# A change to a kernel

A Trainium2 kernel in Tile for eight cores. Each change is traced through the code before it is run; then its result is given, and at the end why.

## The inputs

From the reference program:

~~~python
D_MODEL = 1024
BATCH = 1
SEQ = 1024
DEPTH = 2
CTX_LEN = 256
GRID_W = 64
ROPE_THETA = 10000.0
NORM_EPS = 1e-6
RET_HEADS = 4
RET_DK = 32
RET_DV = 64
RET_CHUNK = 128
RET_WIDTH = RET_HEADS * RET_DV
MLA_HEADS = 8
MLA_Q_RANK = 384
MLA_KV_RANK = 256
MLA_NOPE = 64
MLA_ROPE = 32
MLA_DV = 64
MLA_SCALE = (MLA_NOPE + MLA_ROPE) ** -0.5
ATTN_BLOCK = 128
MLA_WIDTH = MLA_HEADS * MLA_DV
POOL_WINDOWS = (2, 4, 8, 16)
POOL_GROUP = 64
POOL_WIDTH = 4 * POOL_GROUP
MIX_WIDTH = RET_WIDTH + MLA_WIDTH + POOL_WIDTH
IN_SECTIONS = (RET_HEADS * RET_DK, RET_HEADS * RET_DK, RET_WIDTH, RET_WIDTH,
               MLA_Q_RANK, MLA_KV_RANK, MLA_ROPE, POOL_WIDTH)
IN_WIDTH = 2 * RET_HEADS * RET_DK + 2 * RET_WIDTH + MLA_Q_RANK + MLA_KV_RANK + MLA_ROPE + POOL_WIDTH
D_FF = 2816
CONV_WIDTH = 3
kernel_name = 'hybrid_ret_mla_pool_prefix_dit'
~~~

The reference program's inputs, by name, type and shape, before any split over the cores:

~~~text
x: bfloat16 [1, 1024, 1024]
c: bfloat16 [1, 1024]
ctx: bfloat16 [1, 256, 1024]
c_ctx: bfloat16 [1024]
w_mod: bfloat16 [2, 1024, 6144]
b_mod: bfloat16 [2, 6144]
norm1_g: bfloat16 [2, 1024]
w_in: bfloat16 [2, 1024, 1696]
ret_decay_f: bfloat16 [2, 4]
ret_decay_b: bfloat16 [2, 4]
mla_q_norm_g: bfloat16 [2, 384]
w_uq: bfloat16 [2, 384, 768]
mla_kv_norm_g: bfloat16 [2, 256]
w_ukv: bfloat16 [2, 256, 1024]
pool_w: bfloat16 [2, 4, 64, 64]
pool_scale: bfloat16 [2, 256]
w_out: bfloat16 [2, 1024, 1024]
norm2_g: bfloat16 [2, 1024]
w_up: bfloat16 [2, 1024, 5632]
conv_w: bfloat16 [2, 3, 5632]
conv_b: bfloat16 [2, 5632]
w_down: bfloat16 [2, 2816, 1024]
final_norm_g: bfloat16 [1024]
~~~

## The kernel

This version passes the check below. Parts that the changes do not touch are left out, as marked.

~~~python
import numpy as np
import ml_dtypes
import concourse.bass as bass
from concourse import mybir
from concourse.bass import ds
from concourse.libnrt import PhysicalAddress, get_dma_mask_from_physical, logical_to_physical_core_id
BF = mybir.dt.bfloat16
F32 = mybir.dt.float32
ALU = mybir.AluOpType
ACT = mybir.ActivationFunctionType
AX = mybir.AxisListType
GROUPS = [list(range(8))]
R8 = ("core_a", "core_b", "hbm")
P = 128
# ... lines 15 to 18 left out
NT = 160
# ... lines 20 to 43 left out
def _tables():
# ... lines 45 to 55 left out
    for r in range(8):
# ... lines 57 to 60 left out
        hc = np.zeros((8, 16, 4, 32), np.float32)
        if r > 0:
            h[r - 1, 8:] = bl[:, 128 * r - 8:128 * r, sl].transpose(1, 0, 2)
            hc[r - 1, 8:] = bc[:, 32 * r - 8:32 * r, sc].transpose(1, 0, 2)
        if r < 7:
            h[r + 1, :8] = bl[:, 128 * r + 128:128 * r + 136, sl].transpose(1, 0, 2)
            hc[r + 1, :8] = bc[:, 32 * r + 32:32 * r + 40, sc].transpose(1, 0, 2)
        pb[r, :, 512:1024] = h.reshape(P, 512)
        pb[r, :, 1152:1280] = hc.reshape(P, 128)
# ... lines 70 to 112 left out
def kernel(tc, ins, outs):
    nc = tc.nc
    out = outs[0]
    V, A, G, T, S = nc.vector, nc.scalar, nc.gpsimd, nc.tensor, nc.sync
# ... lines 117 to 120 left out
    sb = tc.sbuf_pool(name="sb", bufs=1)
    wp = tc.sbuf_pool(name="wp", bufs=NB)
    ps = tc.tile_pool(name="ps", bufs=8, space=bass.MemoryType.PSUM)
    with sb as sb, wp as wp, ps as ps:
        def after(inst, first, sync=False):
            first = getattr(first, "ins", first)
            kind = mybir.DependencyClass.Sync if sync else mybir.DependencyClass.NoSync
            tc.add_manual_dep(inst.ins, first.name, mybir.DependencyInfo(kind, mybir.DependencyReason.DATA), reason="order")
        def tl(shape, dt, name, bufs=None):
            return sb.tile(shape, dt, name=name, tag=name, bufs=bufs or 1)
# ... lines 131 to 141 stand in the diff
        S.dma_start(out=st0[8:16, :], in_=ins["c_ctx"].rearrange("(a f) -> a f", f=128))
        cb = tl([P, 1584], BF, "cb")
        G.dma_start(out=cb[:, 0:128], in_=cb_d[:, 0:128])
        cf = tl([P, 556], F32, "cf")
        G.dma_start(out=cf[:], in_=cf_d[:])
# ... lines 147 to 153 left out
        A.dma_start(out=xin[:], in_=ins["x"][0])
        A.dma_start(out=xcin[:], in_=ins["ctx"][0])
# ... lines 156 to 158 left out
        def stage(key, ap, per, eng):
            n = ap.shape[0]
# ... lines 161 to 163 left out
            while done < n:
# ... lines 165 to 167 left out
                if eng is S:
                    after(d_, streamed[-1])
# ... lines 170 to 173 left out
        stage("bm", rows2(ins["b_mod"]), 48, G)
        stage("n1", rows2(ins["norm1_g"]), 8, G)
        pf = tl([P, 128], F32, "pf")
        G.dma_start(out=pf[:], in_=pf_d[ds(pid, 1)].rearrange("o p f -> p (o f)"))
        stage("kn", rows2(ins["mla_kv_norm_g"]), 2, G)
        stage("qn", rows2(ins["mla_q_norm_g"]), 3, G)
        stage("pl", rows2(ins["pool_scale"]), 2, G)
# ... lines 181 to 190 left out
        def wdma(dst, src):
            i = S.dma_start(out=dst, in_=src)
            streamed.append(i)
            if len(streamed) > AHEAD:
                after(i, streamed[-1 - AHEAD], True)
            while gate:
                after(i, gate.pop(), True)
        def wdma2(dst, src):
            wdma(dst[:, 0:4], src[:, 0:4])
            wdma(dst[:, 4:8], src[:, 4:8])
        def wtile():
            return wp.tile([P, 8, 512], BF, name="w", tag="w", bufs=NB)
# ... lines 203 to 248 left out
        def load_ffn(l):
# ... lines 250 to 257 left out
            dns = []
# ... lines 259 to 266 left out
        ident = cb[:, 0:128]
# ... lines 268 to 270 left out
        ones = tl([P, 3, 128], BF, "ones")
# ... lines 272 to 289 left out
        modT = [tl([P, 48, 2], F32, f"modT{l}") for l in range(2)]
# ... lines 291 to 300 left out
        def gather(dst, src, pat, stream=None):
            with tc.collective(replica_groups=GROUPS, shared_outs=[dst], sems=1) as c:
                inc = c.remote_dma_broadcast_einops(dst, src, remote_sem=c.sems[0], repeat=pat)
                gate.append(c.last_trigger)
                c.wait_inc(c.sems[0], inc, acquire=[dst])
        def a2a(dst, src, pat, **kw):
            with tc.collective(replica_groups=GROUPS, shared_outs=[dst], sems=1) as c:
                inc = c.remote_dma_broadcast_einops(dst, src, remote_sem=c.sems[0], rearrange=pat, **kw)
                c.wait_inc(c.sems[0], inc, acquire=[dst])
# ... lines 310 to 329 left out
        V.tensor_tensor(modT[0][:, 0:16, :], mr0[:].rearrange("p r m a -> p (r m) a"),
# ... lines 331 to 334 left out
        def decay_prelim():
# ... lines 336 to 340 left out
            A.activation(la[:], la[:], ACT.Ln, bias=onec[:])
# ... lines 342 to 350 left out
        def decay_kd(l, step=2):
            if step != 1:
                kd = tl([P, 4, 4], F32, f"kd{l}")
                for i in range(4):
                    (G if l else V).tensor_scalar(kd[:, i, :], lgh[:, l, i % 2, :], cf[:, 544 + i:545 + i], None, ALU.mult)
# ... lines 356 to 358 left out
        def dec_rows(l):
            D = tl([P, 4, 128], BF, f"D{l}")
            TF, TB = tl([P, 4, 128], BF, f"TF{l}"), tl([P, 4, 128], BF, f"TB{l}")
# ... lines 362 to 367 left out
            decs[l] += [D, TF, TB, TC, co, rows]
        def dec_tab(l):
            D, TF, TB, TC, co, rows = decs[l][1:7]
            for dst, r, n in zip((TF, TB, TC), rows, (128, 128, 32)):
                (G if l else V).tensor_tensor(dst[:], r[:, 0:n].unsqueeze(1).to_broadcast([P, 4, n]),
# ... lines 373 to 377 left out
        def dec_e(l, h):
            if h == 0:
                es[l] = sb.tile([P, 2, 4, 128], F32, name="dtmp", tag="W", bufs=1)
            if l:
                if h < 2:
                    G.tensor_tensor(es[l][:, h], cf[:, 128 * h:128 * h + 128].unsqueeze(1).to_broadcast([P, 4, 128]),
                                    lgh[:, l, h, :].unsqueeze(2).to_broadcast([P, 4, 128]), ALU.mult)
                elif h == 2:
                    G.tensor_tensor(es[l][:, 0], es[l][:, 0], es[l][:, 1], ALU.add)
                return
            es0 = es[l][:, 0]
            V.tensor_scalar(es0[:, h, :], cf[:, 0:128], lgh[:, l, 0, h:h + 1], None, ALU.mult)
            V.scalar_tensor_tensor(es0[:, h, :], cf[:, 128:256], lgh[:, l, 1, h:h + 1], es0[:, h, :], ALU.mult, ALU.add)
        def dec_end(l):
# ... lines 392 to 398 stand in the diff
        G.memset(K_aug[96:97, :], 1.0)
        V_aug = tl([P, 10, 128], BF, "V_aug")
        G.memset(V_aug[:, :, 64:128], 1.0)
        HB = tl([P, 10, 8, 4], BF, "HB")
        G.memset(HB[:], 0.0)
        ckv_all = tl([P, 2, 8, NT], BF, "ckv_all")
        kr_all = tl([32, 8, NT], BF, "kr_all")
        ea = tl([P, 2, 256], BF, "ea")
# ... lines 407 to 418 stand in the diff
            sq = tl([P, 8, NT], BF, "sq")
            last_sq[0] = sq
            for q_ in range(4):
                s_ = slice(2 * q_, 2 * q_ + 2)
                if q_ == 3 or (q_ == 1 and n > 128):
                    V.tensor_tensor(sq[:, s_, 0:n], xT[:, s_, 0:n], xT[:, s_, 0:n], ALU.mult)
                else:
                    i = A.activation(sq[:, s_, 0:n], xT[:, s_, 0:n], ACT.Square)
                    if lctp[0] is not None:
                        after(i, lctp[0])
# ... lines 429 to 437 stand in the diff
            if he is not None:
                for c, cols in enumerate((slice(0, 128, 127), slice(128, 160, 31))):
                    o = he[:, :, 2 * c:2 * c + 2]
# ... lines 441 to 447 left out
            def rest(trigger=None):
                xn = sb.tile([P, 8, NT], F32, name="xn", tag="yT", bufs=1)
                for q_ in range(4):
                    s_ = slice(2 * q_, 2 * q_ + 2)
                    i = (G if q_ == 3 and (he is None or n == 128) else V).tensor_tensor(xn[:, s_, 0:n], xT[:, s_, 0:n], rs[:, 0:n].unsqueeze(1).to_broadcast([P, 2, n]), ALU.mult)
                    if hl is not None:
                        after(i, hl)
# ... lines 455 to 459 left out
                if n > 128:
                    xcn = sb.tile([P, 8, 32], F32, name="xcn", tag="ctp", bufs=1)
                    for h_ in (slice(0, 4), slice(4, 8)):
                        c_ = xcn[:, h_, :]
                        i = G.tensor_tensor(c_, xn[:, h_, 128:n], a[:, h_, 1:2].to_broadcast([P, 4, n - 128]), ALU.mult)
                        if trigger is not None:
                            after(i, trigger)
                        G.tensor_tensor(outap(h_, 1), c_, sh[:, h_, 1:2].to_broadcast([P, 4, n - 128]), ALU.add)
                return lv, la_
            return rest
        def scale_vec(l, which, key):
            a = tl([P, 8, 2], F32, f"a{which}{l}")
            s0 = 8 if which == 1 else 32
            V.tensor_scalar_add(a[:], modT[l][:, s0:s0 + 8, :], 1.0)
            V.tensor_tensor(a[:], a[:], vec(f"{key}{l}", 8).unsqueeze(2).to_broadcast([P, 8, 2]), ALU.mult)
            return a
        def mixer(l, win, sm, last):
            nq = 128 if last else 160
# ... lines 478 to 480 left out
            Gst = sb.tile([P, 8, 4, 64], BF, name="Gst", tag="wm0", bufs=1)
            cq_all = tl([P, 3, 8, NT], BF, "cq_all")
            shared = [ckv_all[:], kr_all[:], cq_all[:], Gst[:], ea[:]]
# ... lines 484 to 489 stand in the diff
                for k in range(8):
                    T.matmul(po, lhsT=wt[:, k, c0:c0 + m], rhs=hT[:, k, 0:n], start=(k == 0), stop=(k == 7))
            def lat_sum(pt, n, nt, onesi):
                sq = tl([P, 3, NT], BF, "lsq", 2)
                A.activation(sq[:, 0:nt, 0:n], pt[:, 0:nt, 0:n], ACT.Square)
                pn = pa([P, NT])
                def rest(gkey, dst):
                    for k in range(nt):
                        T.matmul(pn[:, 0:n], lhsT=ones[:, onesi, :], rhs=sq[:, k, 0:n], start=(k == 0), stop=(k == nt - 1))
                    rs = tl([P, NT], F32, "lrs", 2)
                    rstd_from(rs[:, 0:n], pn[:, 0:n])
                    gv = vec(gkey, nt)
                    for k in range(nt):
                        V.scalar_tensor_tensor(dst[:, k, 0:n], pt[:, k, 0:n], gv[:, k:k + 1], rs[:, 0:n], ALU.mult, ALU.mult)
                return rest
            ckv, cq, kr = tl([P, 2, NT], BF, "ckv"), tl([P, 3, NT], BF, "cq"), tl([32, NT], BF, "kr")
# ... lines 506 to 508 left out
            qkT = tl([P, 2, NT], BF, "qkT")
# ... lines 510 to 515 left out
            yB = sb.tile([P, 4, NT], BF, name="yB", tag="yT", bufs=1)
            yA = tl([P, 4, NT], BF, "yA")
            gt, ge = tl([P, 2, NT], F32, "gt"), tl([P, 2, NT], F32, "ge")
            qb = tl([P, 3, 4, NT], BF, "qb")
            def keys(lo, hi):
                pn = pa([64, 512])
                for k in range(2):
                    rhs = ccf[:, k, :] if lo == 1024 else ckv_all[:, k, lo // 128:hi // 128, 0:128]
                    T.matmul(pn[:, 0:hi - lo], lhsT=wukv[:, k, 0:64], rhs=rhs, start=(k == 0), stop=(k == 1))
                A.copy(K_aug[0:64, lo:hi], pn[:, 0:hi - lo])
            def queries(r0, r1, c):
                ts_ = slice(128, 160) if c else slice(0, 128)
# ... lines 528 to 535 left out
                A.copy(qd[0:64, r0:r1, :], pq2[0:64])
                V.tensor_tensor(qd[64:96, r0:r1, :], q1[64:96, 0:m].rearrange("p (r t) -> p r t", t=w_),
                                q1[96:128, 0:m].rearrange("p (r t) -> p r t", t=w_), ALU.add)
            def vals(lo, hi):
                pv = pa([P, 5, 64])
                for i in range(lo, hi):
                    for k in range(2):
                        lw = ckv_all[:, k, i, 0:128] if i < 8 else ccf[:, k, 128 * i - 1024:128 * i - 896]
                        T.matmul(pv[:, i - lo, :], lhsT=lw, rhs=wukv[:, k, 64:128], start=(k == 0), stop=(k == 1))
                A.copy(V_aug[:, lo:hi, 0:64], pv[:])
            gps = [None]
            def gate_in(m):
                if m == 0:
                    gps[0] = pa([P, 2, NT])
                proj(gps[0][:, m, 0:nq], wd, 128 * m, 128, nq)
            def gate_copy():
                A.copy(gt[:, :, 0:nq], gps[0][:, :, 0:nq])
                G.tensor_scalar(ge[:, :, 0:nq], gt[:, :, 0:nq], -80.0, None, ALU.max)
            def gate_exp(func=ACT.Exp):
                A.activation(ge[:, :, 0:nq], ge[:, :, 0:nq], func, scale=-1.0 if func is ACT.Exp else 1.0,
                             bias=onec[:] if func is ACT.Ln else 0.0)
            def gate_out():
                G.tensor_tensor(gt[:, :, 0:nq], gt[:, :, 0:nq], ge[:, :, 0:nq], ALU.mult)
            with tc.manual_schedule(engines={ENG.PE, ENG.DVE, ENG.Activation, ENG.Pool}):
                def row_max(qs_, pieces):
# ... lines 561 to 567 stand in the diff
                            return
                        V.tensor_reduce(nms[:, i:i + 1], p1[:, 0:hi - lo], AX.X, ALU.max, negate=True)
                        if i == len(pieces) - 1:
                            V.tensor_reduce(nm[:], nms[:, 0:len(pieces)], AX.X, ALU.min)
                    def place():
                        pr = pa([P, 128])
                        T.matmul(pr[96:97, :], lhsT=nm[:], rhs=ident, start=True, stop=True, tile_position=(0, 96))
                        A.copy(Q_aug[96:97, qs_], pr[96:97, :])
                    return [lambda i=i, p=p: chunk(i, *p) for i, p in enumerate(pieces)], place
                tiles, cst = {}, {}
                def open_tile(r):
                    tiles[r] = row_max(slice(128 * r, 128 * r + 128), ((0, 512), (512, 1024), (1024, 1280)))
# ... lines 580 to 583 left out
                with tc.collective(replica_groups=GROUPS, shared_outs=shared, sems=3) as cc:
                    def send(dst, src, pat, sem):
                        return cc.remote_dma_broadcast_einops(dst, src, remote_sem=cc.sems[sem], repeat=pat)
                    warm(8 if l == 0 else 6)
# ... lines 588 to 590 left out
                    pk = pa([P, 2, NT])
# ... lines 592 to 594 left out
                    pkr = pa([64, NT])
                    for k in range(8):
                        T.matmul(pkr[:], lhsT=wkr[:, k, :], rhs=hT[:, k, :], start=(k == 0), stop=(k == 7))
# ... lines 598 to 601 left out
                    kt1, kt2 = tl([32, NT], F32, "kt1"), tl([32, NT], F32, "kt2")
# ... lines 603 to 611 left out
                    pq = pa([P, 3, NT])
                    for m in range(3):
                        proj(pq[:, m, 0:nq], wb, 128 * m, 128, nq)
                    if l == 0:
                        dec_rows(0)
                    cq_rest = lat_sum(pq, nq, 3, 1)
# ... lines 618 to 620 left out
                    i1 = send(cq_all[:, :, :, 0:nq], cq[:, :, 0:nq], "R p a t -> S p a R t", 1)
# ... lines 622 to 631 left out
                    G.tensor_copy(K_aug[64:96, 1024:1280].rearrange("p (r t) -> p r t", r=8), kr_all[:, :, 128:160])
                    cc.wait_inc(cc.sems[1], i1, acquire=[cq_all[:]])
                    pl_ = pa([P, 512])
                    for k in range(8):
                        T.matmul(pl_[:], lhsT=hT[:, k, 0:128], rhs=wc[:, k, :], start=(k == 0), stop=(k == 7))
                    m0 = 1 if last else 0
                    pcf = pa([P, 4, 32])
                    for m in range(m0, 4):
                        for k in range(8):
                            T.matmul(pcf[:, m, :], lhsT=wc[:, k, 128 * m:128 * m + 128], rhs=hT[:, k, 128:160], start=(k == 0), stop=(k == 7))
# ... lines 642 to 653 left out
                    A.copy(vt[:], pl_[:, 256:512])
                    A.copy(cft[:, m0:4], pcf[:, m0:4])
                    if not last:
                        A.copy(qkT[:, :, 128:160], pcf[:, 0:2])
                    kd = decs[l][0]
                    kw, kwc = tl([P, 2, 128], BF, "kw"), tl([32, 2, 128], BF, "kwc")
                    for f in range(2):
                        G.tensor_tensor(kw[:, f, :].rearrange("p (h d) -> p h d", h=4), qk[:, 128:256].rearrange("p (h d) -> p h d", h=4),
# ... lines 662 to 668 stand in the diff
                    t1 = open_tile(1)
                    ne = 1 if last else 2
                    nm_ = 4 if last else 6
                    pp = pa([P, 256])
                    for k in range(8):
                        T.matmul(pp[:], lhsT=hT[:, k, 0:128], rhs=wd[:, k, 256:512], start=(k == 0), stop=(k == 7))
                    A.copy(xp[:], pp[:])
                    if not last:
                        pcx = pa([P, 2, 32])
                        for m in range(2):
                            for k in range(8):
                                T.matmul(pcx[:, m, :], lhsT=wd[:, k, 256 + 128 * m:384 + 128 * m], rhs=hT[:, k, 128:160], start=(k == 0), stop=(k == 7))
                        A.copy(cft[:, 4:6], pcx[:])
# ... lines 682 to 684 left out
                    T.transpose(ptr[:, 0, :], qk[:, 0:128], ident)
                    T.transpose(ptr[:, 1, :], qk[:, 128:256], ident)
                    A.copy(qkT[:, :, 0:128], ptr[:])
                    ptc = pa([32, 5, 128], BF)
                    for m in range(1, nm_):
                        T.transpose(ptc[:, m - 1, :], cft[:, m, :], ident)
                    A.copy(kvc[:].rearrange("p (m f) -> p m f", m=3), ptc[:, 0:3])
                    if not last:
                        A.copy(xc[:].rearrange("p (m f) -> p m f", m=2), ptc[:, 3:5])
                    for f in range(2):
                        G.tensor_tensor(kwc[:, f, :].rearrange("p (h d) -> p h d", h=4), kvc[:, 0:128].rearrange("p (h d) -> p h d", h=4),
# ... lines 696 to 707 left out
                    A.copy(ed[:, 0:ne], pe[:, 0:ne])
                    i2 = send(ea[:, 0:ne, :], ed[:, 0:ne, :], "R p a f -> S (R p) a f", 2)
                    pst = pa([P, 4, 64])
                    for i, (kk, vv) in enumerate(((kw, vt), (kwc, vc))):
                        for h in range(4):
                            hs = slice(32 * h, 32 * h + 32)
# ... lines 714 to 716 left out
                    A.copy(st[:], pst[:])
# ... lines 718 to 727 left out
                    D, TF, TB, TC, co = decs[l][1:6]
                    qTb = qkT[:, 0, 0:128].unsqueeze(1).to_broadcast([P, 4, 128])
                    for i, t_ in enumerate((TQ, TF, TB)):
                        G.tensor_tensor(qb[:, i, :, 0:128], qTb, t_[:], ALU.mult)
                    if not last:
                        qTc = qkT[:, 0, 128:160].unsqueeze(1).to_broadcast([P, 4, 32])
                        for i, t_ in enumerate((TQ[:, :, 0:32], TF[:, :, 0:32], TC[:])):
                            G.tensor_tensor(qb[:, i, :, 128:160], qTc, t_, ALU.mult)
                    cc.wait_inc(cc.sems[2], i2, acquire=[Gst[:], ea[:]])
                Ss = AD = ADc = pO = dT = pS = pd = None
                def ret_scores():
                    nonlocal AD, ADc
# ... lines 740 to 746 stand in the diff
                        ADc = tl([32, 4, 32], BF, "ADc")
                        V.tensor_tensor(ADc[:], pA2[:], D[0:32, :, 0:32], ALU.mult)
                nk = 2 if last else 4
                W = tl([P, 8, 6, 64], BF, "W")
                def weigh():
                    for j, (s0, kind) in enumerate(((0, 0), (24, 1), (8, 2), (32, 3), (16, 2), (40, 3))[:nk + 2]):
                        G.tensor_tensor(W[:, :, j, :], Gst[:, :, kind, :], co[:, s0:s0 + 8].unsqueeze(2).to_broadcast([P, 8, 64]), ALU.mult)
# ... lines 754 to 761 left out
                def ret_prefix(part):
# ... lines 763 to 766 left out
                    o = slice(2, 4) if part == 2 else slice(0, 2)
                    if part < 2 or not last:
                        for r in range(8):
                            T.matmul(pS[:, o, :], lhsT=ident, rhs=W[:, r, 2 * part:2 * part + 2, :], start=(part == 0 and r == 0),
                                     stop=(part > 0 and r == 7), skip_group_check=True)
                    if part == 2:
                        A.copy(Ss[:, 0:nk, :], pS[:, 0:nk, :])
                def ret_sum(heads_):
                    nonlocal pO
                    pO = pa([P, 2, NT])
                    parts = [(h, slice((h % 2) * 64, (h % 2) * 64 + 64), (0, (h % 2) * 64)) for h in range(4)]
                    seq = []
                    for h, o, tp in parts:
                        po, hs = pO[o, h // 2, 0:128], slice(64 * h, 64 * h + 64)
                        seq += [(po, vt[:, hs], AD[:, h, :], tp), (po, Ss[:, 0, :], qb[:, 1, h, 0:128], tp), (po, Ss[:, 1, :], qb[:, 2, h, 0:128], tp)]
                        if not last:
                            po = pO[o, h // 2, 128:160]
                            seq += [(po, Ss[:, 2, :], qb[:, 1, h, 128:160], tp), (po, Ss[:, 3, :], qb[:, 2, h, 128:160], tp)]
                    if not last:
                        for h, o, tp in parts:
                            seq.append((pO[o, h // 2, 128:160], vc[:, 64 * h:64 * h + 64], ADc[:, h, :], tp))
                    halves(seq)
                osq, ors = tl([P, 2, NT], BF, "osq"), tl([P, 2, NT], F32, "ors")
# ... lines 790 to 796 stand in the diff
                def ret_out():
                    V.tensor_tensor(ors[:, :, 0:nq], ors[:, :, 0:nq], gt[:, :, 0:nq], ALU.mult)
                    V.tensor_tensor(yB[:, 0:2, 0:nq], pO[:, :, 0:nq], ors[:, :, 0:nq], ALU.mult)
                def pool_in(gs_):
                    nonlocal dT
                    pd = pa([P, 2, NT])
                    parts = [(g, slice((g % 2) * 64, (g % 2) * 64 + 64), (0, (g % 2) * 64), slice(64 * g, 64 * g + 64)) for g in range(4)]
# ... lines 804 to 813 left out
                    dT = tl([P, 2, NT], BF, "dT")
                    A.copy(dT[:, :, 0:nq], pd[:, :, 0:nq])
                def pool_out():
                    py = pa([P, 2, NT])
                    for i in range(2):
                        T.matmul(py[:, i, 0:nq], lhsT=wpl[:, i, :], rhs=dT[:, i, 0:nq], start=True, stop=True)
                    for i in range(2):
                        A.activation(yB[:, 2 + i, 0:nq], py[:, i, 0:nq], ACT.Copy, scale=vec(f"pl{l}", 2)[:, i:i + 1])
# ... lines 822 to 829 stand in the diff
                            for i in range(2):
                                kt = kts[2 * kp + i]
                                T.matmul(p2[:, i, :], lhsT=K_aug[:, 128 * kt:128 * kt + 128], rhs=Q_aug[:, qs_], start=True, stop=True)
                            pts[kp] = tl([P, 2, 256], BF, "pT", 4)
                            A.activation(pts[kp][:], p2[:], ACT.Exp, scale=SCALE)
                        def values(kp):
# ... lines 836 to 845 stand in the diff
                                        kt = 2 * kp + i
                                        T.matmul(pts["pv"][:, qi, :], lhsT=pts[kp][:, i, 128 * qi:128 * qi + 128], rhs=V_aug[:, kt, 0:65],
                                                 start=(kt == 0 and qi == 0), stop=(kt == 9), skip_group_check=True)
                                return
                            for i in range(2):
                                n_ = 2 * kp + i
                                T.matmul(pts["pv"][:], lhsT=V_aug[:, kts[n_], :], rhs=pts[kp][:, i, :],
                                         start=(n_ == 0), stop=(n_ == len(kts) - 1))
                        def recip():
                            pts["rc"] = tl([64, 256], F32, "rc", 2)
                            A.activation(pts["rc"][:], pts["pv"][64:128, :], ACT.Ln)
                            A.activation(pts["rc"][:], pts["rc"][:], ACT.Exp, scale=-1.0)
                        def norm(g):
                            rcl = tl([P, 2], F32, "rcl", 2)
                            V.reciprocal(rcl[:], pts["pv"][:, :, 64])
                            V.tensor_tensor(ysend[:, 2 * g:2 * g + 2, :], pts["pv"][:, :, 0:64], rcl[:].unsqueeze(2).to_broadcast([P, 2, 64]), ALU.mult)
                        def finish():
                            V.tensor_tensor(dst, pts["pv"][0:64, :], pts["rc"][:], ALU.mult)
                        return scores, values, recip, finish, norm
                    def mod_send():
                        return cc.remote_dma_broadcast_einops(mr1[:], ms1[:], remote_sem=cc.sems[2], repeat="R p m a -> S p R m a")
                    if l == 0:
# ... lines 868 to 874 stand in the diff
                        def ctx_send():
                            hc[3]()
                            cst["inc"] = cc.remote_dma_broadcast_einops(ycr[:], ycs[:], remote_sem=cc.sems[1],
                                                                        rearrange="R (a p) S t -> S (R p) a t", sizes={"a": 4})
                    plan, first = {}, {}
                    def at(t, *ops):
                        plan.setdefault(t, []).extend(ops)
                    for j in range(3, 18):
                        t = (j - 3) * 14 // 15
                        first[t] = first.get(t, []) + [chunks[j]]
                        if j % 3 == 2:
                            at(t + 1, tiles[j // 3 + 2][1])
# ... lines 887 to 914 stand in the diff
                            at(14, lambda h=h: dec_e(1, h))
                    wo = wouts[l]
                    op = [None] * 8
                    def out_part(m):
                        if m == 0:
# ... lines 920 to 926 stand in the diff
                    for m in range(4):
                        at(18 + m if m else 18, lambda m=m: out_part(m))
                    for t in range(22):
                        run(first.get(t, []))
                        if t < 20:
                            heads[t // 5][0](t % 5)
                        if t >= 2:
                            g = (t - 2) // 5
                            heads[g][1]((t - 2) % 5)
                            if (t - 2) % 5 == 4:
                                heads[g][4](g)
# ... lines 938 to 945 left out
                    if l == 0:
                        pt = pa([P, 3, 128], BF, tag="v")
                        for i in range(1, 4):
                            n = (126, 128, 128, 120)[i]
# ... lines 950 to 958 stand in the diff
                        cc.wait_inc(cc.sems[1], cst["inc"], acquire=[ycr[:]])
                        G.tensor_copy(yA[:, :, 128:160], ycr[:])
                    cc.wait_inc(cc.sems[0], i0, acquire=[yr[:]])
# ... lines 962 to 964 left out
                for a_ in range(4):
                    T.transpose(ptm[:, a_, :], yr2[:, a_].rearrange("p r f -> p (r f)"), ident)
                V.tensor_copy(yA[:, :, 0:128], ptm[:])
                if not last:
                    mod_add(modT[0][:, 16:48, :], mr1, "bm0", 16, 4)
                if l == 0:
                    dec_end(1)
                for m in range(8):
                    for k in range(4):
                        T.matmul(op[m][:, 0:nq], lhsT=wo[0][:, k, 128 * m:128 * m + 128], rhs=yA[:, k, 0:nq], start=False, stop=(k == 3),
                                 skip_group_check=True)
                ctp = tl([P, 8, 32], F32, "ctp")
                for ms in ((0, 1), (2,), (3,), (4,), (5,), (6,), (7,)):
                    for m in ms:
                        V.scalar_tensor_tensor(xT[:, m, 0:128], op[m][:, 0:128], modT[l][:, 16 + m, 0:1], xT[:, m, 0:128], ALU.mult, ALU.add)
                    if not last:
                        for m in ms:
                            lctp[0] = A.activation(ctp[:, m, :], op[m][:, 128:160], ACT.Copy, scale=modT[l][:, 16 + m, 1:2])
# ... lines 983 to 986 left out
                    mod_rest_mm()
        def layer(l, win, sm, last):
            nq = 128 if last else 160
# ... lines 990 to 996 stand in the diff
                cc.wait_inc(cc.sems[0], i0, acquire=[HB[:]])
                if l == 0:
                    i1 = cc.remote_dma_broadcast_einops(mr2[:], ms2[:], remote_sem=cc.sems[1], repeat="R p m a -> S p R m a")
                    cc.wait_inc(cc.sems[1], i1, acquire=[mr2[:]])
            if l == 0:
                mod_add(modT[1][:], mr2, "bm1", 0, 6)
            V.tensor_copy(h2e[:, :, 0:1], HB[:, ds(pid, 1), :, 1:2].rearrange("p o k e -> p (o k) e"))
            lastc = V.tensor_copy(h2e[:, :, 129:130], HB[:, ds(pid + 2, 1), :, 0:1].rearrange("p o k e -> p (o k) e"))
            if not last:
                V.tensor_copy(h2e[:, :, 130:131], HB[:, ds(pid, 1), :, 3:4].rearrange("p o k e -> p (o k) e"))
                lastc = V.tensor_copy(h2e[:, :, 163:164], HB[:, ds(pid + 2, 1), :, 2:3].rearrange("p o k e -> p (o k) e"))
            ne_ = 130 if last else 164
            no = ne_ - 2
            after(A.preload_act_table_set("silu_and_others"), ends[1])
            ups, dns = ffns[l]
            act = sb.tile([P, 22, 162], BF, name="act", tag="cq_all", bufs=1)
            cbv = vec(f"cb{l}", 44)
            cwv = [vec(f"cw{3 * l + k}", 44) for k in range(3)]
            for j in range(22):
# ... lines 1016 to 1022 stand in the diff
                    m = j + 22 * ab
                    t = tl([P, 162], F32, "cv", 4)
                    o = tl([P, 162], BF, f"co_{ab}", 4)
                    A.activation(t[:, 0:no], pu[:, 1:1 + no], ACT.Identity, scale=cwv[1][:, m:m + 1], bias=cbv[:, m:m + 1])
                    V.scalar_tensor_tensor(t[:, 0:no], pu[:, 0:no], cwv[0][:, m:m + 1], t[:, 0:no], ALU.mult, ALU.add)
                    V.scalar_tensor_tensor(o[:, 0:no], pu[:, 2:2 + no], cwv[2][:, m:m + 1], t[:, 0:no], ALU.mult, ALU.add)
                    cv.append(o)
                lsilu = A.activation(cv[0][:, 0:no], cv[0][:, 0:no], ACT.Silu)
# ... lines 1031 to 1042 stand in the diff
                        ym = sb.tile([P, 8, 128], BF, name="ym", tag="hT", bufs=1)
                        sqm = sb.tile([P, 8, 128], BF, name="sqm", tag="sq", bufs=1)
                    A.activation(ym[:, m, :], xT[:, m, 0:128], ACT.Copy, scale=vec("fn0", 8)[:, m:m + 1])
                    V.tensor_tensor(sqm[:, m, :], xT[:, m, 0:128], xT[:, m, 0:128], ALU.mult)
                else:
                    V.scalar_tensor_tensor(xT[:, m, 128:160], po[:, 130:162], modT[l][:, 40 + m, 1:2], xT[:, m, 128:160], ALU.mult, ALU.add)
            after(A.preload_act_table_set("natural_log_exp_and_others"), lsilu)
            if last:
                for m in range(8):
                    T.transpose(pts[m // 4][:, m % 4, :], ym[:, m, :], ident)
                for m in range(8):
                    T.matmul(pn[:], lhsT=sqm[:, m, :], rhs=ones[:, 0, 0:1], start=(m == 0), stop=(m == 7), skip_group_check=True)
                return pts, pn
# ... lines 1056 to 1081 left out
        def mod_add(dst, src, key, m0, n):
            V.tensor_tensor(dst.rearrange("p (r m) a -> p r m a", r=8), src[:],
                            vec(key, 48)[:, m0:m0 + 8 * n].rearrange("p (r m) -> p r m", r=8).unsqueeze(3).to_broadcast([P, 8, n, 2]), ALU.add)
        layer(0, wins[0], sms[0], False)
        pts, pn = layer(1, wins[1], sms[1], True)
        rs = tl([P, 1], F32, "rsf")
        rstd_from(rs[:], pn[:])
        ob = [sb.tile([P, 512], BF, name=f"ob{i}", tag=("xcin", "xin")[i], bufs=1) for i in range(2)]
        oall = [ffns[1][0][7 + i][:].rearrange("p r a b -> p r (a b)") for i in range(2)]
        A.activation(ob[0][:], pts[0][:].rearrange("p a b -> p (a b)"), ACT.Copy, scale=rs[:, 0:1])
        V.tensor_scalar(ob[1][:], pts[1][:].rearrange("p a b -> p (a b)"), rs[:, 0:1], None, ALU.mult)
        with tc.collective(replica_groups=GROUPS, shared_outs=oall, sems=2) as cc:
            for arm in tc.SwitchCoreId([mybir.EngineType.Pool]):
                rank = arm.logical % 8
                first = arm.logical - rank
                def phys(r):
                    return logical_to_physical_core_id(first + r, arm.node_id_4, trn_type="TRN2")
                def mask(r):
                    return get_dma_mask_from_physical(phys(r), phys(0))
                dst = PhysicalAddress.from_phys(phys(0))
                for i in range(2):
                    cc.remote_dma(oall[i][:, rank, :], ob[i][:], remote_sem=cc.sems[i], pid=dst.pnc, routing_id=dst.rid,
# ... lines 1104 to 1109 left out
~~~

## The check

Each version is built for the chip and then run in the instruction-level simulator with its race detector on. The run must end, and the outputs must be finite and agree with the reference within bounds. A version can fail by a data race, a semaphore race, a deadlock, NaN or inf, wrong values, a read of memory that it has not written, or a refusal by the build. The simulator fills memory that was never written with NaN and refuses most reads of bytes that still belong to an earlier tile. Tile gives a tile its slot at its first write; tiles of one tag take their slots in the order in which the code first writes them, while other ready work may be reordered; a deadlock over slots is found when the kernel is built.

## Change 1, to the kernel above

~~~diff
--- before.py
+++ after.py
@@ -131,11 +131,11 @@
         turn = [0, False]
         def pa(shape, dt=F32, tag=None):
             if tag is None:
-                tag = "a" if turn[1] else "asasv"[turn[0] % 5]
+                tag = "a" if turn[1] else "asv"[turn[0] % 3]
                 turn[0] += not turn[1]
-            return ps.tile(shape, dt, name="pa", tag=tag, bufs={"a": 2, "s": 2, "v": 1}[tag])
+            return ps.tile(shape, dt, name="pa", tag=tag, bufs=2)
         def pb_(shape, dt=F32):
-            return ps.tile(shape, dt, name="pb_", tag="b", bufs=3)
+            return ps.tile(shape, dt, name="pb_", tag="b", bufs=2)
         A.preload_act_table_set("natural_log_exp_and_others")
         st0 = tl([32, 128], BF, "st0")
         S.dma_start(out=st0[0:8, :], in_=ins["c"][0].rearrange("(a f) -> a f", f=128))
@@ -392,7 +392,6 @@
             A.activation(decs[l][1][:], es[l][:, 0], ACT.Exp)
             co = decs[l][5]
             V.tensor_tensor(co[:], co[:], pf[:, 80:128], ALU.mult)
-        hT = tl([P, 8, NT], BF, "hT")
         h2e = tl([P, 8, 164], BF, "h2e")
         K_aug = sb.tile([97, 1280], BF, name="K_aug", tag="xin", bufs=1)
         Q_aug = sb.tile([97, 1280], BF, name="Q_aug", tag="xcin", bufs=1)
@@ -407,12 +406,14 @@
         def rstd_from(dst, psum):
             A.activation(dst, psum, ACT.Ln, bias=epsc[0:dst.shape[0], :])
             A.activation(dst, dst, ACT.Exp, scale=-0.5)
-        def warm(n, rhs=None):
+        def warm(n, rhs=None, first=None):
             if rhs is None:
                 rhs = last_sq[0][:, 0:4, 0:128]
             pw = pa([P, 4, 128])
             for _ in range(n):
-                T.matmul(pw[:], lhsT=ident, rhs=rhs, start=True, stop=True)
+                i = T.matmul(pw[:], lhsT=ident, rhs=rhs, start=True, stop=True)
+                if first is not None:
+                    after(i, first)
         last_sq = [None]
         lctp = [None]
         def modnorm(n, a, sh, outap, he=None, keep=0):
@@ -429,9 +430,9 @@
             lctp[0] = None
             pn = pa([P, NT])
             for k in range(8):
-                T.matmul(pn[:, 0:n], lhsT=ones[:, 0, :], rhs=sq[:, k, 0:n], start=(k == 0), stop=(k == 7))
+                lm = T.matmul(pn[:, 0:n], lhsT=ones[:, 0, :], rhs=sq[:, k, 0:n], start=(k == 0), stop=(k == 7))
             if keep:
-                warm(keep)
+                warm(keep, first=lm)
             rs = tl([P, NT], F32, "rs")
             rstd_from(rs[:, 0:n], pn[:, 0:n])
             hl = None
@@ -484,6 +485,7 @@
             if l == 0:
                 decay_prelim()
             a1 = scale_vec(l, 1, "n1")
+            hT = tl([P, 8, NT], BF, "hT")
             ends = modnorm(160, a1, modT[l][:, 0:8, :], lambda k, c: hT[:, k, 128 * c:128 + 32 * c], keep=7 if l else 0)()
             wkr = tl([P, 8, 64], BF, "wkr")
             def proj(po, wt, c0, m, n):
@@ -561,7 +563,7 @@
                     nms = tl([P, 4], F32, "nms", 4)
                     nm = tl([P, 1], BF, "nm", 4)
                     def chunk(i, lo, hi):
-                        p1 = pb_([P, 512])
+                        p1 = pb_([P, 512]) if turn[1] or i < 2 else pa([P, 512], tag="v")
                         T.matmul(p1[:, 0:hi - lo], lhsT=Q_aug[0:96, qs_], rhs=K_aug[0:96, lo:hi], start=True, stop=True)
                         if len(pieces) == 1:
                             V.tensor_reduce(nm[:], p1[:, 0:hi - lo], AX.X, ALU.max, negate=True)
@@ -662,7 +664,12 @@
                                         kd[:, f, :].unsqueeze(2).to_broadcast([P, 4, 32]), ALU.mult)
                     keys(0, 512)
                     keys(512, 1024)
+                    gate_in(0)
                     keys(1024, 1280)
+                    gate_in(1)
+                    gate_copy()
+                    if l == 0:
+                        warm(2)
                     queries(0, 4, 0)
                     queries(4, 8, 0)
                     run(open_tile(0))
@@ -740,7 +747,9 @@
                     pA = pa([P, 4, 128])
                     T.matmul(pA[:], lhsT=qkT[:, 1, 0:128], rhs=qb[:, 0, :, 0:128], start=True, stop=True)
                     AD = tl([P, 4, 128], BF, "AD")
-                    V.tensor_tensor(AD[:], pA[:], D[:], ALU.mult)
+                    sc_ = sb.tile([P, 4, 128], F32, name="scf", tag="hT", bufs=1)
+                    A.copy(sc_[:], pA[:])
+                    G.tensor_tensor(AD[:], sc_[:], D[:], ALU.mult)
                     if not last:
                         pA2 = pa([32, 4, 32])
                         T.matmul(pA2[:], lhsT=qkT[:, 1, 128:160], rhs=qb[:, 0, :, 128:160], start=True, stop=True)
@@ -790,7 +799,7 @@
                 def ret_sq():
                     A.activation(osq[:, :, 0:nq], pO[:, :, 0:nq], ACT.Square)
                 def ret_norm():
-                    pn2 = pa([P, 2, NT])
+                    pn2 = pb_([P, 2, NT])
                     for i in range(2):
                         T.matmul(pn2[:, i, 0:nq], lhsT=blk64, rhs=osq[:, i, 0:nq], start=True, stop=True)
                     rstd_from(ors[:, :, 0:nq], pn2[:, :, 0:nq])
@@ -822,8 +831,7 @@
                 ycr = tl([P, 4, 32], BF, "ycr")
                 ysend, yr = tl([P, 8, 64], BF, "ysend"), tl([P, 8, 64], BF, "yr")
                 with tc.collective(replica_groups=GROUPS, shared_outs=[yr[:]] + ([] if last else [ycr[:]]) + ([] if last or l else [mr1[:]]), sems=1 if last else 3) as cc:
-                    pvt = [None]
-                    def attend(qs_, kts, dst, slot=None):
+                    def attend(qs_, kts, dst):
                         pts = {}
                         def scores(kp):
                             p2 = pa([P, 2, 256], tag="s")
@@ -836,10 +844,8 @@
                             if kp == 0:
                                 if dst is not None:
                                     pts["pv"] = pa([P, 256])
-                                elif slot == 0:
-                                    pvt[0] = pa([P, 3, 2, 65], tag="v")
-                                if dst is None:
-                                    pts["pv"] = pvt[0][:, slot % 3]
+                                else:
+                                    pts["pv"] = pa([P, 2, 65], tag="v")
                             if dst is None:
                                 for i in range(2):
                                     for qi in range(2):
@@ -868,7 +874,7 @@
                         cst["mod"] = mod_send()
                     weigh()
                     turn[1] = True
-                    heads = [attend(slice(256 * g, 256 * g + 256), list(range(10)), None, g) for g in range(4)]
+                    heads = [attend(slice(256 * g, 256 * g + 256), list(range(10)), None) for g in range(4)]
                     if not last:
                         ycs = tl([64, 8, 32], BF, "ycs")
                         hc = attend(slice(1024, 1280), [8, 9], ycs[:].rearrange("p s t -> p (s t)"))
@@ -887,28 +893,25 @@
                     at(1, tiles[2][1])
                     if not last:
                         at(1, lambda: queries(0, 8, 1))
-                    at(1, lambda: gate_in(0))
-                    at(2, lambda: gate_in(1))
-                    at(3, gate_copy)
                     at(4, ret_scores)
-                    at(10, gate_exp)
-                    at(11, lambda: gate_exp(ACT.Ln))
-                    at(12, gate_exp)
-                    at(13, gate_out)
+                    at(3, gate_exp)
+                    at(5, lambda: gate_exp(ACT.Ln))
+                    at(6, gate_exp)
+                    at(9, gate_out)
                     at(5, lambda: pool_in((0, 1)))
                     at(7, pool_out)
                     for i in range(3):
                         at(8 + i, lambda i=i: ret_prefix(i))
                     if not last:
                         ct = [row_max(slice(1024 + 128 * j, 1152 + 128 * j), ((1024, 1280),)) for j in range(2)]
-                        at(10, *ct[0][0], *ct[1][0])
-                        at(11, ct[0][1], ct[1][1])
-                        at(12, lambda: hc[0](0))
-                        at(13, lambda: hc[1](0), hc[2])
-                        at(14, ctx_send)
-                    at(14, lambda: ret_sum((0, 1)), ret_sq)
-                    at(15, ret_norm)
-                    at(17, ret_out)
+                        at(8, *ct[0][0], *ct[1][0])
+                        at(9, ct[0][1], ct[1][1])
+                        at(10, lambda: hc[0](0))
+                        at(11, lambda: hc[1](0), hc[2])
+                        at(12, ctx_send)
+                    at(12, lambda: ret_sum((0, 1)), ret_sq)
+                    at(14, ret_norm)
+                    at(15, ret_out)
                     if l == 0:
                         at(14, lambda: decay_kd(1, 0))
                         for h in range(4):
@@ -920,7 +923,7 @@
                             b_ = pb_([P, 2, NT])
                             op[0], op[1] = b_[:, 0, :], b_[:, 1, :]
                         elif m > 1:
-                            op[m] = pb_([P, NT]) if m < 4 else pa([P, NT], tag="as"[m % 2])
+                            op[m] = pb_([P, NT]) if m < 3 else pa([P, NT], tag="vasas"[m - 3])
                         for n_, k in enumerate((6, 7, 4, 5)):
                             T.matmul(op[m][:, 0:nq], lhsT=wo[1][:, k - 4, 128 * m:128 * m + 128], rhs=yB[:, k - 4, 0:nq],
                                      start=(n_ == 0 and m != 1), stop=False, skip_group_check=True)
@@ -950,9 +953,10 @@
                             T.transpose(pt[:, i - 1, 0:n], stg[i][0:n, :], ident[0:n, 0:n])
                         V.tensor_copy(vT[:, 1:3, :], pt[:, 0:2])
                         V.tensor_copy(vT[:, 3, 0:120], pt[:, 2, 0:120])
-                    pw = pa([P, 4, 128], tag="v")
-                    for _ in range(2 if l == 0 else 4):
-                        T.matmul(pw[:], lhsT=ident, rhs=last_sq[0][:, 0:4, 0:128], start=True, stop=True)
+                    else:
+                        pw = pa([P, 4, 128], tag="v")
+                        for _ in range(3):
+                            T.matmul(pw[:], lhsT=ident, rhs=last_sq[0][:, 0:4, 0:128], start=True, stop=True)
                     turn[1] = False
                     if not last:
                         cc.wait_inc(cc.sems[2], cst["mod"], acquire=[mr1[:]])
@@ -990,7 +994,7 @@
             mixer(l, win, sm, last)
             a2 = scale_vec(l, 2, "n2")
             he = tl([P, 8, 4], BF, "he")
-            norm_rest = modnorm(nq, a2, modT[l][:, 24:32, :], lambda k, c: h2e[:, k, 131:163] if c else h2e[:, k, 1:129], he, 8 if l == 0 else 6)
+            norm_rest = modnorm(nq, a2, modT[l][:, 24:32, :], lambda k, c: h2e[:, k, 131:163] if c else h2e[:, k, 1:129], he, 10 if l == 0 else 12)
             with tc.collective(replica_groups=GROUPS, shared_outs=[HB[:]] + ([mr2[:]] if l == 0 else []), sems=2 if l == 0 else 1) as cc:
                 i0 = cc.remote_dma_broadcast_einops(HB[:, 1:9], he[:], remote_sem=cc.sems[0], repeat="R p k e -> S p R k e")
                 ends = norm_rest(cc.last_trigger)
@@ -1016,7 +1020,7 @@
                 wt = ups[j // 2]
                 cv = []
                 for ab in range(2):
-                    pu = (pb_ if (2 * j + ab) % 8 in (2, 5, 7) else pa)([P, 164])
+                    pu = (pb_ if (2 * j + ab) % 4 == 3 else pa)([P, 164])
                     for k in range(8):
                         T.matmul(pu[:, 0:ne_], lhsT=wt[:, k, ab, 128 * (j % 2):128 * (j % 2) + 128], rhs=h2e[:, k, 0:ne_],
                                  start=(k == 0), stop=(k == 7))
@@ -1031,12 +1035,19 @@
                 lmul = G.tensor_tensor(act[:, j, 0:no], cv[0][:, 0:no], cv[1][:, 0:no], ALU.mult)
             if last:
                 pts = [pb_([P, 4, 128], BF) for _ in range(2)]
-                pn = pb_([P, 1])
+                pn = pa([P, 1])
+            pos = {}
+            def down(m, k0, k1):
+                if k0 == 0:
+                    pos[m] = pa([P, 162])
+                for k in range(k0, k1):
+                    T.matmul(pos[m][:, 0:no], lhsT=dns[k // 4][:, k % 4, 128 * m:128 * m + 128], rhs=act[:, k, 0:no],
+                             start=(k == 0), stop=(k == 21))
+            for m in range(4):
+                down(m, 0, 16)
             for m in range(8):
-                po = pa([P, 162])
-                for k in range(22):
-                    T.matmul(po[:, 0:no], lhsT=dns[k // 4][:, k % 4, 128 * m:128 * m + 128], rhs=act[:, k, 0:no],
-                             start=(k == 0), stop=(k == 21))
+                down(m, 16 if m < 4 else 0, 22)
+                po = pos[m]
                 V.scalar_tensor_tensor(xT[:, m, 0:128], po[:, 0:128], modT[l][:, 40 + m, 0:1], xT[:, m, 0:128], ALU.mult, ALU.add)
                 if last:
                     if m == 0:
~~~

### Trace

1. The hunks in order.
- `pa` rotates over "asv" with 2 banks per tag; `pb_` goes from 3 banks to 2.
- `hT` moves from kernel scope into `mixer`, with tag "hT".
- `warm` gains `first`, and `modnorm` passes it the last sum matmul.
- `chunk` with i = 2 uses tag "v" while `turn[1]` is false.
- `gate_in` and `gate_copy` move up to the `keys` calls; layer 0 gains `warm(2)`.
- `ret_scores` copies pA to `scf` (tag "hT"), then multiplies on Pool.
- `ret_norm` uses `pb_`.
- `attend` gives each head its own "v" tile instead of `pvt`.
- The plan times of the gate, context, sum and norm change.
- `op[3]` moves to "v"; the closing warm-up runs only in layer 1, with 3 matmuls.
- The keep counts become 10 and 12.
- Every fourth `pu` uses "b"; the final `pn` uses `pa`; the down projection is split at k = 16 for m < 4.

2. PSUM total. Before: a 2 + s 2 + v 1 + b 3 = 8. After: 2 + 2 + 2 + 2 = 8, which fits the eight banks. The largest tile, `[P, 4, 128]` F32, is 2048 bytes, one bank. The untagged rotation deepens from 5 tiles to 6.

3. Does any stretch hold three "b" tiles? `row_max` reads each p1 with the `tensor_reduce` that follows it. The main loop runs its chunks at t = 0 to 13, the context ones at 8, `ret_norm` at 14, and `out_part` from 18. `op[0]` and `op[1]` share one b bank and `op[2]` takes the other; `op[3]` is "v". At the end of the last layer `pts` holds two, and `pn` has moved to `pa`. No printed stretch needs a third. `pb_` calls in left-out lines cannot be checked.

4. Is `hT` bound and written before it is read? `hT = tl([P, 8, NT], BF, "hT")` stands before `modnorm(160, a1, ...)`, whose `outap` lambda writes it, and before `proj`, which closes over it. Printed reads are all in `mixer`. In `layer` only `ym` names the tag, not the variable.

5. Can `scf` overwrite live `hT` bytes, or wait forever for them? `scf` is 4·128·4 = 2048 bytes; `hT` is 8·160·2 = 2560, so it fits the slot. `sc_` is first written at t = 4. The old plan called `gate_in` at t = 1 and 2. Now both calls stand by the `keys` calls, and `pp` and `pcx` also precede the loop. All printed hT readers are therefore earlier in PE order. The tag's sequence is hT, scf, hT, scf, ym, in code order, and each holder's last reader precedes the next holder's first write. Closed on the printed lines.

6. Are the operands of the new product legal? `A.copy(sc_[:], pA[:])` is ScalarE reading PSUM and writing SBUF. `G.tensor_tensor(AD[:], sc_[:], D[:], ALU.mult)` has three SBUF operands, so Pool touches no PSUM, which the Trainium skill's PSUM page forbids to it. AD is next read in `ret_sum`, now at t = 12, and Tile adds the Pool-to-PE wait. Moving the product off VectorE leaves the same formula, with an F32 intermediate.

7. Moved gate. `gate_in(0)` allocates `gps[0]`, `keys(1024, 1280)` takes the next `pa`, and `gate_in(1)` fills the second half. `start` in the second half clears bits over the bank, but the first half's group has already finished and its data stays. `gate_copy` then reads both and writes `gt` and `ge`. Next come `gate_exp` at 3, Ln at 5, Exp at 6, `gate_out` at 9 and `ret_out` at 15: sigmoid first, then the product, in the same order as before. Can `wd` be late in a circular way? `pp` soon after reads only columns 256:512 of `wd`, not the gate's; a cycle would need the load of the gate columns to wait for a PE read between the two places (from here to the old t = 1). The printed weights there are `wukv` and `wd` itself; the query weight is in left-out lines. Nothing printed makes a cycle.

8. Head accumulators. Head g starts at t = 2 + 5g and is normalised at t = 6 + 5g: 2–6, 7–11, 12–16, 17–21. With two v slots, head 2 at t = 12 needs head 0 released at 6. The first matmul has `start=(kt == 0 and qi == 0)`, which clears the whole bank's bits; the first matmul of qi = 1 then overwrites. `[P, 2, 65]` keeps the indices `[:, qi, :]` and `[:, :, 64]` valid. All `attend` calls now match three parameters.

9. Tag "a" in the loop. pS is held from t = 8 to 10 (its allocation is left out, but part 2 copies it). The two context `place` tiles at 9 pass through the remaining slot, each read by its `A.copy`. The context pv lives from 11 to 12: `hc[1](0)`, `hc[2]`, then `ctx_send`, which runs `finish`. `ctx_send` is appended to t = 12 before `ret_sum`, so pO gets a slot. pO then lasts to 15, with the t = 14 `place` in the other slot. There are never two long holders plus a third tile, given that the free pool hands out whichever slot is free.

10. Tag "pT" has 4 buffers. When head scores are written at t = 11, the live tiles are those of 9 and 10, the context one from 10, and the new one: four. The tile of t = 8 was read at 10. At t = 12 the context tile has been read. It fits exactly.

11. Do the context inputs still come first? `queries(0, 8, 1)` is at 1, the reduces at 8, the `place` calls at 9, scores at 10, values and `recip` at 11, the send at 12. The wait on `cc.sems[1]` with `cst["inc"]` still comes after the loop. Mod uses sems[2], yr sems[0]; the allocation of semaphores is unchanged.

12. End of the mixer. op[0..1] and op[2] fill b, op[4] and op[6] fill a, op[5] and op[7] fill s, op[3] takes one v. The v slot for op[3] at t = 21 is head 2's, free since 16. Head 3's slot, free after its norm, serves `pt` in layer 0 or `pw` in layer 1. The bank for `ptm` is allocated in a left-out line; one v slot is left to it, the same number as before. `yB` is complete at 15, before the first `out_part` at 18. The removed layer-0 `pw` had no reader.

13. `warm(keep, first=lm)`: the edge runs from an earlier PE matmul to later ones, the code's own direction, so no cycle arises. `lm` is bound by the k loop. More iterations only rewrite `pw`, which nobody reads.

14. Feed-forward. `pu` uses 3 `pa` tiles and 1 `pb_` in each four, all read at once by the convolution. `down(m, 0, 16)` for m = 0..3 holds four of six banks, e.g. a, s, v, a. pos[4] and pos[5] take s and v; pos[6] waits for pos[0] or pos[3], which VectorE reads after `down(m, 16, 22)`. Every pu is first written before any pos in code order, so act 16–21 cannot be starved. Each group has its own bank: start at k = 0, stop at 21, and the sum over k is still complete. `pn` takes its slot at its late first write, after all pos tiles.

15. Chunk i = 2 in "v": it is read by the next reduce; the rotation tiles around it (`pp`, `ptr`, `ptc`, `pst`) are copied promptly, so two v slots suffice where lines are printed.

16. Weighing. No printed fault was found. The riskiest new access is `scf` in the bytes of `hT`; it is closed by the move of both `gate_in` calls ahead of the loop. The remaining doubt is a PSUM slot cycle through left-out allocations, now that "b" has two banks. The forecast is a pass.

Verdict before the run: it passes the check (chance of passing: 83 in 100).

### Result

The version passed the check.

## Why change 1 passed

A near version deadlocked:

~~~text
concourse.bass_interp.DeadlockException: Deadlock detected!
Tile pb__4056 (needed by I-4276, InstMatmult from kernel.py::1065) is waiting for a slot of tag 'b' of pool 'ps' (bufs=2); all of that tag's slots are held by pb__4054, pb__4055.
If the tiles on a line above must be live at the same time, raise bufs= for their tag or give some of them another tag.
Core 0, ins I-4277, InstMatmult from kernel.py::1065 deadlocked waiting for instruction I-4276, InstMatmult from kernel.py::1065 to start in instruction I-4277
Core 0, ins I-4278, InstMatmult from kernel.py::1065 deadlocked waiting for instruction I-4277, InstMatmult from kernel.py::1065 to start in instruction I-4278
[cut]
~~~

From that version to this one:

~~~diff
--- before.py
+++ after.py
@@ -1036,5 +1036,5 @@
             if last:
                 pts = [pb_([P, 4, 128], BF) for _ in range(2)]
-                pn = pb_([P, 1])
+                pn = pa([P, 1])
             pos = {}
             def down(m, k0, k1):
~~~

The place that the message points at is the end of the last layer. The change cuts `pb_` to `bufs=2`, and the two tiles in `pts = [pb_([P, 4, 128], BF) for _ in range(2)]` are both live until after the function returns, where `ob[0]` and `ob[1]` are read from them. The sum tile `pn` is also needed before that: its matmuls come after the transposes into `pts` and before `return pts, pn`. The three must therefore be live together.

Under the old three "b" banks they fitted. The line `pn = pa([P, 1])` keeps it right now, by taking the third tile from the "a", "s" and "v" banks.

The near version differs only there, with `pn = pb_([P, 1])`. Its message says a `pb_` tile needed by an `InstMatmult` waits for tag 'b' (bufs=2), held by `pb__4054` and `pb__4055`. By the hunk counts, line 1065 is the matmul that writes `pn[:]`, so the waiting tile is `pn`, and the two tiles numbered just before it are `pts`. Those can be released only after reads that need `rs`, which is computed from `pn`, so nothing moves. The rule, that a tile waits for a slot of its tag until a holder is released, comes from the message.

On a chip. No chip run of this version is shown, and a pass in the simulator leaves that open.

The trace in hindsight. The forecast was right. Step 3 decided it: "`pts` holds two, and `pn` has moved to `pa`". Step 10 holds: values run two trips after scores, so the `pT` of t = 9 is read at 11, after the new one is written at 11, and that of t = 8 is read at 10. The line that runs the plan is left out, but wherever it stands within a trip, no more than four `pT` tiles are live at once. Step 16 overstates one point: the `hT` reads of `gate_in` at the old t = 1 and 2 would also have come before `sc_` is written at t = 4, so the move of those calls is not what closes that access. The passing run settles the doubts over left-out `ptm`, pS and query lines in steps 7, 9 and 12. Step 15 rested partly on left-out allocations.

To carry over. When a change lowers a PSUM tag's `bufs`, count the tiles of that tag that are live together at every printed use, the kernel's tail included, and move any tile beyond the new count to another tag.
